# A change to a kernel

A Trainium2 kernel in raw Bass. Each change is traced through the code before it is run; then its result is given, and at the end why.

## The inputs

From the reference program:

~~~python
D_MODEL = 1024
BATCH = 1
SEQ = 256
DEPTH = 2
DEC_BATCH = 8
DEC_SEQ = 4
PAST_LEN = 2048
PAGE_SIZE = 128
N_BRANCH = 4
BRANCH_WIDTH = D_MODEL // N_BRANCH
EPS = 1e-6
GLA_HEADS = 4
GLA_HEAD_K = BRANCH_WIDTH // GLA_HEADS // 2
GLA_HEAD_V = BRANCH_WIDTH // GLA_HEADS
GLA_GATE_RANK = 16
GLA_GATE_TAU = 16.0
GLA_CHUNK = 32
MLA_HEADS = 4
MLA_NOPE_DIM = 64
MLA_ROPE_DIM = 32
MLA_V_DIM = BRANCH_WIDTH // MLA_HEADS
MLA_Q_LORA = 256
MLA_KV_LORA = 128
ROPE_THETA = 10000.0
Q_BLOCK = 128
RWKV_HEADS = 4
RWKV_HEAD = BRANCH_WIDTH // RWKV_HEADS
RWKV_DECAY_LORA = 64
RWKV_A_LORA = 64
RWKV_GATE_LORA = 128
RWKV_LN_EPS = 64e-5
MLSTM_HEADS = 4
MLSTM_HEAD_QK = BRANCH_WIDTH // MLSTM_HEADS
MLSTM_HEAD_V = BRANCH_WIDTH // MLSTM_HEADS
MLSTM_CHUNK = 64
MEM_LEN = 256
CA_HEADS = 4
CA_HEAD_DIM = D_MODEL // CA_HEADS
D_FF = 2816
CONV_W = 3
GLA_SIZES = (GLA_HEADS * GLA_HEAD_K, GLA_HEADS * GLA_HEAD_K, GLA_HEADS * GLA_HEAD_V, GLA_GATE_RANK, GLA_HEADS * GLA_HEAD_V)
~~~

The reference program's inputs, by name, type and shape:

~~~text
x_prompt: float32 [1, 256, 1024]
x_sample: float32 [8, 4, 1024]
mem_prompt: float32 [1, 256, 1024]
cache_ckv: float32 [2, 160, 128, 128]
cache_kpe: float32 [2, 160, 128, 32]
page_table: int32 [8, 16]
cache_mem_k: float32 [2, 8, 256, 4, 256]
cache_mem_v: float32 [2, 8, 256, 4, 256]
state_gla: float32 [2, 8, 4, 32, 64]
state_rwkv: float32 [2, 8, 4, 64, 64]
state_rwkv_shift: float32 [2, 8, 1024]
state_mlstm_c: float32 [2, 8, 4, 64, 64]
state_mlstm_n: float32 [2, 8, 4, 64]
state_mlstm_m: float32 [2, 8, 4]
state_conv: float32 [2, 8, 2, 2816]
norm_pre_mix: float32 [2, 1024]
norm_post_mix: float32 [2, 1024]
norm_pre_ca: float32 [2, 1024]
norm_post_ca: float32 [2, 1024]
norm_pre_ffn: float32 [2, 1024]
norm_post_ffn: float32 [2, 1024]
w_in: float32 [2, 1024, 7352]
gla_w_gate2: float32 [2, 16, 128]
gla_b_gate: float32 [2, 128]
gla_norm: float32 [2, 64]
mla_norm_q: float32 [2, 256]
mla_norm_kv: float32 [2, 128]
mla_w_uq: float32 [2, 256, 384]
mla_w_uk: float32 [2, 4, 128, 64]
mla_w_uv: float32 [2, 4, 128, 64]
rwkv_mu: float32 [2, 1024]
rwkv_w0: float32 [2, 256]
rwkv_w2: float32 [2, 64, 256]
rwkv_a0: float32 [2, 256]
rwkv_a2: float32 [2, 64, 256]
rwkv_g2: float32 [2, 128, 256]
rwkv_k_k: float32 [2, 256]
rwkv_k_a: float32 [2, 256]
rwkv_r_k: float32 [2, 4, 64]
rwkv_ln_w: float32 [2, 256]
rwkv_ln_b: float32 [2, 256]
mlstm_i_bias: float32 [2, 4]
mlstm_f_bias: float32 [2, 4]
mlstm_norm: float32 [2, 256]
w_branch: float32 [2, 4, 256, 1024]
w_out: float32 [2, 1024, 1024]
ca_norm_mem: float32 [2, 1024]
ca_w_q: float32 [2, 1024, 1024]
ca_w_k: float32 [2, 1024, 1024]
ca_w_v: float32 [2, 1024, 1024]
ca_w_o: float32 [2, 1024, 1024]
ffn_w_up: float32 [2, 1024, 5632]
ffn_conv_w: float32 [2, 3, 2816]
ffn_conv_b: float32 [2, 2816]
ffn_w_down: float32 [2, 2816, 1024]
~~~

## The kernel

This version passes the check below. Parts that the changes do not touch are left out, as marked.

~~~python
from contextlib import ExitStack
import numpy as np
import concourse.bass as bass
from concourse import mybir
F32 = mybir.dt.float32
I32 = mybir.dt.int32
ALU = mybir.AluOpType
ACT = mybir.ActivationFunctionType
AX = mybir.AxisListType
P = 128
D = 1024
KD = D // P
L = 2
TP, NB, TS = 256, 8, 4
# ... lines 15 to 21 stand in the diff
KF = FF // P
MEM = 256
CH = 64
NCH = TP // CH
# ... lines 26 to 30 left out
SCALE_MLA = 96.0 ** -0.5
SCALE_CA = 256.0 ** -0.5
GQ, GK, GR, CQ, CKV, MIX1, MIX2, MQ, MK, MO, RW = 0, 1, 2, 4, 6, 7, 8, 9, 11, 13, 15
# ... lines 34 to 36 left out
for _name, _n in (("pre_mix", 8), ("post_mix", 8), ("pre_ca", 8), ("post_ca", 8), ("pre_ffn", 8), ("post_ffn", 8),
# ... lines 38 to 56 left out
SLOT = 16
RING = 5
ROW = 160
GEMM_BANKS = 4
def plan():
    tiles, at = [], 0
    def add(stage, index, n, reader, hold=False):
        nonlocal at
        tiles.append((stage, index, at, n, reader))
        if not hold:
            at += n
# ... lines 68 to 76 left out
    for j in range(KD):
        add("mem_k", j, KD, "act")
    for half in range(2):
        add("mem_v", (half, 0), 4 * KD, "act", hold=True)
        add("mem_v", (half, 1), 4 * KD, "act")
    for stage in ("out", "ca_q", "ca_o"):
        for j in range(KD):
            add(stage, j, KD, "act")
    for j in range(KF):
        add("ffn_a", j, KD, "act")
        add("ffn_g", j, KD, "dve")
    for j in range(KD):
        add("down", j, KF, "act")
    return tiles, at
MEM_SQUARES_AT, MEM_SUMS_AT = (2, 3), (3, 3)
TILES, NBLOCK = plan()
NSLOT = -(-NBLOCK // SLOT)
READER = [t[4] for t in TILES]
# ... lines 95 to 100 stand in the diff
                not any(u[2] < end and u[2] + u[3] > s * SLOT for u in TILES[g + 1:]))
STAGES = {
    "norm_squares": ("pre_mix_sq", "mem_sq", "post_mix_sq", "pre_ca_sq", "post_ca_sq", "pre_ffn_sq", "post_ffn_sq"),
    "norm_sums": ("pre_mix_ss", "mem_ss", "post_mix_ss", "pre_ca_ss", "post_ca_ss", "pre_ffn_ss", "post_ffn_ss"),
# ... lines 105 to 125 left out
def program(nc, t_in, t_out):
    with ExitStack() as ctx:
# ... lines 128 to 135 left out
        def at(name, n=1):
            return S(name), n + PLACE.get(name, 0)
        ring = sb("weight_ring", [P, RING, SLOT * P])
# ... lines 139 to 142 left out
        X = sb("x_residual", [P, KD, N])
        H = sb("h_normed", [P, KD, N])
        O = sb("o_branches", [P, KD, N])
        SQ = sb("squares", [P, KD, N])
# ... lines 147 to 149 left out
        RS = sb("rstd", [P, N])[:, :]
        r_hs = sb("rwkv_last_rows", [P, 8, NB])
# ... lines 152 to 154 left out
        ps = ctx.enter_context(nc.psum_tensor("banks", [P, 8, 512], F32))
        def carve(word, *shape):
            n = int(np.prod(shape))
            assert word + n <= WORK, (word, n)
            a = work[:, word:word + n]
            if len(shape) == 2:
                a = a.rearrange("p (a b) -> p a b", a=shape[0])
            elif len(shape) == 3:
                a = a.rearrange("p (a b c) -> p a b c", a=shape[0], b=shape[1])
            return a, word + n
        def C(name, n=None, rows=P, r0=0):
            n = {"ident": P, "ones": P}.get(name, 1) if n is None else n
            return con[r0:r0 + rows, CON[name]:CON[name] + n]
        def V(name, j=0, rows=P):
            return vec[0:rows, VEC[name] + j:VEC[name] + j + 1]
        def M(name, a, b, r0=0, r1=P):
            return mat[r0:r1, MAT[name] + a:MAT[name] + b]
# ... lines 172 to 180 stand in the diff
        g_t3, w0 = carve(w0, N)
        g_cum, w0 = carve(w0, N)
        g_eb, w0 = carve(w0, N)
        g_enb, w0 = carve(w0, N)
        g_ebe, w0 = carve(w0, N)
        g_q, w0 = carve(w0, N)
        g_k, w0 = carve(w0, N)
        g_ke, w0 = carve(w0, N)
        g_ktok, w0 = carve(w0, 3, P)
        g_att, w0 = carve(w0, 3, 512)
        sqf = SQ[:, :, :].rearrange("p a b -> p (a b)")
        g_vb = sqf[:, 0:4 * NB * 64].rearrange("p (h n) -> p h n", h=4)
        g_st, w0 = carve(w0, NCH + 1, 64)
        g_ra, w0 = carve(w0, 2, N)
        g_s0, w0 = carve(w0, NB, 64)
        g_s1, _ = carve(g0, NB, 64)
        m_cqn, w0 = carve(g0, 2, N)
        m_qn, w0 = carve(w0, 2, N)
        m_rr, w0 = carve(w0, 2, N)
        m_ta, w0 = carve(w0, N)
        m_tb, w0 = carve(w0, N)
        m_kt, _ = carve(g0, 4, 512)
        m_ck, w0 = carve(w0, N)
        m_cktok, w0 = carve(w0, 3, P)
        m_kp, w0 = carve(w0, N)
        m_qp, w0 = carve(w0, N)
        m_ql, w0 = carve(w0, 4, N)
# ... lines 208 to 221 stand in the diff
        m_po = sqf[:, 1152:1152 + NS]
        m_pot = sqf[0:NS, 1280:1280 + P]
        m_os = sqf[0:64, 1408:1408 + P]
        m_row = sqf[0:1, 1536:1536 + P]
        m_tops = sqf[0:1, 1664:1664 + NS]
        m_sums = sqf[:, 1700:1702]
        m_recs = sqf[0:64, 1702:1703]
        m_krt = sqf[:, 1792:2304]
        m_kr = [O[:, :, :].rearrange("p a b -> p (a b)")[:, 4 * N + i * 512:4 * N + (i + 1) * 512] for i in range(2)]
        prf = PR[:, :, :].rearrange("p a b -> p (a b)")
        l_x, l_t = O[:, 2, :], O[:, 3, :]
# ... lines 233 to 238 left out
        l_g, w0 = carve(m_end, N)
        l_mo, w0 = carve(w0, 1 + NB)
        l_m0, w0 = carve(w0, NB)
        assert L_WORK + 8500 <= m_end
        w0 = L_WORK
        l_gw, w0 = carve(w0, 24)
        l_kw, w0 = carve(w0, 3, 256)
        l_w, w0 = carve(w0, 4, 416)
        l_vb, w0 = carve(w0, 4, NB * 64)
        l_c0, w0 = carve(w0, 2, NB * 64)
        l_n0, w0 = carve(w0, 2, NB)
        l_nbc, w0 = carve(w0, 2, NB, 64)
        l_so, w0 = carve(w0, 2, NB)
        l_qw, w0 = carve(w0, 2, NS)
        l_den, w0 = carve(w0, 2, N)
        l_h, w0 = carve(w0, 2, N)
        l_r, w0 = carve(w0, 2, N)
        l_cp, w0 = carve(w0, 2, 64)
        l_np, w0 = carve(w0, 2)
        r_tw, w0 = carve(0, N)
        r_sg, w0 = carve(w0, N)
        r_s, w0 = carve(w0, 2, N)
        r_a, w0 = carve(w0, 2, N)
        r_g, w0 = carve(w0, 2, N)
        r_kk, w0 = carve(w0, 2, N)
        r_t, w0 = carve(w0, 2, N)
        r_cs, w0 = carve(w0, 2, N)
        r_csx, w0 = carve(w0, 2, N)
        r_cse, w0 = carve(w0, 2, N)
        r_rk, w0 = carve(w0, 2, N)
        r_al, w0 = carve(w0, 2, N)
        r_be, w0 = carve(w0, 2, N)
        r_ka, w0 = carve(w0, 2, N)
        r_rh, w0 = carve(w0, 2, N)
        r_bo, w0 = carve(w0, 2, N)
        r_d = work[:, w0 - 5 * 2 * N:w0 - 5 * 2 * N + 8 * (EXT - 1)].rearrange("p (a b) -> p a b", a=8)
        r_tok, w0 = carve(w0, 4, 256)
        r_at, w0 = carve(w0, 4, P)
        r_tm, w0 = carve(w0, 4, P)
        r_tt, w0 = carve(w0, 4, P)
        r_x, w0 = carve(w0, 4, P)
        r_off, w0 = carve(w0, 4, P)
        r_bt, w0 = carve(w0, 4, P)
        r_rb, w0 = carve(w0, 4, P)
        r_rkm, w0 = carve(w0, 4, P)
        r_bv, w0 = carve(w0, 256)
        r_gt, w0 = carve(w0, 2, P)
        r_u, w0 = carve(w0, 256)
        r_st, w0 = carve(w0, 2, 64)
        r_s0, w0 = carve(w0, 2, NB * 64)
        r_ub = prf[:, 0:2048].rearrange("p (h n) -> p h n", h=4)
        r_vb = prf[:, 2048:4096].rearrange("p (h n) -> p h n", h=4)
        r_sh, w0 = carve(w0, 8, 1 + NB)
        r_tok2, w0 = carve(w0, 4, 256)
        r_bv2, w0 = carve(w0, 256)
        r_gt2, w0 = carve(w0, 2, P)
# ... lines 295 to 301 left out
        c_mem, w0 = carve(0, KD, MEM)
        c_mkt, w0 = carve(w0, KD, MEM)
        c_mv, w0 = carve(w0, 2, D)
        c_rs = c_mv[:, 0, 0:MEM]
        c_kv = []
        for i in range(4):
            a, w0 = carve(w0, 2 * D)
            c_kv.append(a)
        c_pts, w0 = carve(w0, NB, 2, P)
        c_mx, w0 = carve(w0, 8)
# ... lines 312 to 319 stand in the diff
        f_a, w0 = carve(w0, 2, EXC)
        f_c, w0 = carve(w0, 2, EXC - 2)
        f_s, w0 = carve(w0, KF, 2 * NB)
        f_o, w0 = carve(w0, KF, 2 * (1 + NB))
# ... lines 324 to 333 left out
        def bc(ap, shape):
            return ap.broadcast_to(shape)
# ... lines 336 to 348 left out
        def dma(eng, name, dst, src):
            dq[name] = dq.get(name, 0) + 16
            eng.dma_start(dst, src).then_inc(S(name), 16)
        with nc.Block() as block:
            @block.sync
            def _(sp):
                sp.dma_start(con[:, :], t_in["const"]).then_inc(S("load_once"), 16)
                sp.dma_start(X[:, :, :], t_in["x"]).then_inc(S("load_once"), 16)
                sp.dma_start(pages[:, :], t_in["pages"]).then_inc(S("load_once"), 16)
                sp.wait_ge(*at("load_once", 48))
        with nc.Fori(0, L) as layer:
            def dram(name, group=t_in):
                a = group[name][bass.ds(layer, 1)]
                k = len(a.shape)
                if k == 3:
                    return a.rearrange("o p a -> (o p) a")
                if k == 4:
                    return a.rearrange("o p a b -> (o p) a b")
                return a.rearrange("o p a b c -> (o p) a b c")
            def dram_out(name):
                return dram(name, t_out)
            with nc.Block() as block:
                @block.sync
                def _(sp):
                    def slot(s):
                        if s >= RING:
                            sp.wait_ge(*at("gemm_done", slot_done(s - RING)))
                        src = t_in["w"][bass.ds(layer, 1), s].rearrange("o p a -> (o p) a")
                        sp.dma_start(ring[:, s % RING, :], src).then_inc(S(f"slot_full{s % RING}"), 16)
                    def cache(b):
                        at_b = [sp.value_load(pages[0:1, b * PAGES + p:b * PAGES + p + 1], min_val=0, max_val=POOL - 1)
                                for p in range(PAGES)]
                        if b >= KV_SLOTS:
                            sp.wait_ge(*at("mla_pv", b - KV_SLOTS + 1))
# ... lines 383 to 404 stand in the diff
                    dma(pool, "stores", dram_out("gla_p"), g_st[:, NCH, :])
                    dma(pool, "stores", dram_out("gla_s"), g_s1[:, :, :])
                    pool.wait_ge(*at("mla_norm"))
                    dma(pool, "stores", dram_out("ckv"), m_ck[:, :])
                    dma(pool, "stores", dram_out("kpe"), m_kp[0:32, :])
                    pool.wait_ge(*at("mla_done"))
                    pool.wait_ge(*at("stores", 64))
                    dma(pool, "load_ml", l_c0[:, :, :], dram("ml_c"))
                    dma(pool, "load_ml", l_n0[:, :, :], dram("ml_n"))
                    pool.wait_ge(*at("ml_state"))
                    dma(pool, "stores_ml", dram_out("ml_c_s"), l_c0[:, :, :])
                    dma(pool, "stores_ml", dram_out("ml_n_s"), l_n0[:, :, :])
                    dma(pool, "stores_ml", dram_out("ml_c_p"), l_cp[:, :, :])
                    dma(pool, "stores_ml", dram_out("ml_n_p"), l_np[:, :])
                    dma(pool, "stores_ml", dram_out("ml_m_ps"), l_mo[0:4, :])
# ... lines 420 to 445 left out
                def _(pe):
                    mm = nc.tensor.matmul
                    def add(out, lhs, rhs):
                        return mm(out, lhs, rhs, start=False, stop=True, skip_group_check=True)
                    def put(out, lhs, rhs):
                        return mm(out, lhs, rhs, start=True, stop=True, skip_group_check=True)
                    def turn(out, in_):
                        k = in_.shape[0]
                        return nc.tensor.transpose(out, in_, ident[0:k, 0:k])
                    fences = [0]
                    def fence(ins):
                        fences[0] += 1
                        ins.then_inc(S("rows_free"), 1)
                        pe.wait_ge(*at("rows_free", fences[0]))
# ... lines 460 to 462 left out
                    def gemm(g, rhs, lhs=None, width=N, normed=None):
                        stage, _, first, n, _ = TILES[g]
# ... lines 465 to 468 left out
                        if lhs is None:
                            for k in range(n):
                                slot_here(first + k)
                                if normed:
                                    pe.wait_ge(*at(normed + "_done", k + 1))
# ... lines 474 to 481 left out
                        last.then_inc(S("gemm_done"), 1)
                    def slot_here(i):
                        s = i // SLOT
                        if s >= arrived[0]:
                            pe.wait_ge(*at(f"slot_full{s % RING}", 16 * (s // RING + 1)))
# ... lines 487 to 560 left out
                    mm(ps[:, 2, 0:N], C("ones"), SQ[:, 3, :], start=False, stop=True)
                    put(ps[:, 3, 0:N], C("ones"), SQ[:, 4, :]).then_inc(S("mla_ss"), 1)
                    pe.wait_ge(*at("mla_norm"))
                    for j in range(4):
                        for k in range(2):
                            last = mm(ps[:, 2 + j, 0:N], M("uq", k * 512 + j * P, k * 512 + (j + 1) * P), m_cqn[:, k, :],
                                      start=k == 0, stop=k == 1)
                    pe.wait_ge(*at("gla_done"))
                    for i, (c0, n) in enumerate(TT):
                        last = turn(ps[0:n, 6, i * P:(i + 1) * P], m_ck[:, c0:c0 + n])
# ... lines 571 to 573 left out
                        hb, hp = 64 * (h % 2), h // 2
                        last = put(ps[:, h, 0:N], M("uk", hp * P, (hp + 1) * P, hb, hb + 64), m_qn[hb:hb + 64, hp, :])
                    last.then_inc(S("mla_ql"), 1)
                    pe.wait_ge(*at("mla_qlc"))
# ... lines 578 to 595 stand in the diff
                                          start=b == 0, stop=b == qt)
                        last.then_inc(S("mla_ol"), 1)
                    pe.wait_ge(*at("mla_qs"))
                    def q_rows(b, k):
                        c = 64 * b + 48 - 16 * k
                        return m_qz[:, c:c + 64]
                    for b in range(NB):
                        out = ps[64 * (b % 2):64 * (b % 2) + 64, 7, NS * (b // 2):NS * (b // 2) + NS]
                        mm(out, q_rows(b, 0), m_ck[:, TP:N], start=b < 2, stop=False, skip_group_check=True)
                        add(out, m_qpz[0:32, 64 * b:64 * b + 64], m_kp[0:32, TP:N])
                    add(ps[:, 7, 0:P], ident, C("bias_own", P)).then_inc(S("mla_own"), 1)
# ... lines 607 to 624 left out
                    def maxima(g):
                        pe.wait_ge(*at("mla_top", g + 1))
                        turn(ps[0:1, 7, 0:P], m_top[:, g:g + 1]).then_inc(S("mla_topt"), 1)
                    def maxima_back(g):
                        pe.wait_ge(*at("mla_max_s", g + 1))
                        turn(ps[:, 7, P:P + 1], m_row).then_inc(S("mla_maxt"), 1)
                    def attend(g):
# ... lines 632 to 634 left out
                        turn(ps[0:NS, 7, 2 * P:3 * P], m_po).then_inc(S("mla_pt_s"), 1)
# ... lines 636 to 638 left out
                        for b in (2 * g, 2 * g + 1):
# ... lines 640 to 645 left out
                            last.then_inc(S("mla_pv"), 1)
                    def outputs(g):
                        pe.wait_ge(*at("mla_os", g + 1))
                        turn(ps[:, 7, 0:64], m_os).then_inc(S("mla_ot"), 1)
# ... lines 650 to 692 left out
                    for h in range(4):
                        if h >= 2:
                            pe.wait_ge(*at("ml_w", h - 1))
                        bias, qk = ps[:, 4 + h % 2, :], ps[:, 6 + h % 2, :]
# ... lines 697 to 885 left out
                    gates = tiles_of("gate", "up")
# ... lines 887 to 891 left out
                    for g, t in gates[1:]:
                        if t == ("up", (0, 2)) + t[2:]:
                            pe.wait_ge(*at("rw_done"))
                        if t[0] == "gate":
                            gemm(g, lambda k: H[:, k, :])
                        else:
                            gemm(g, lambda k: O[:, 2 * t[1][1] + k, :])
                            if t[1] == MEM_SUMS_AT:
                                sum_squares("mem", sq=c_mkt)
                    for g, t in tiles_of("mem_k"):
                        gemm(g, lambda k: c_mem[:, k, :], width=MEM, normed="mem" if t[1] == 0 else None)
                    for g, t in tiles_of("mem_v"):
                        tok = t[1][1]
                        gemm(g, None, lhs=lambda k: c_mem[:, k, tok * P:(tok + 1) * P])
                    pe.wait_ge(*at("mixed", KD))
                    projection("out", lambda k: PR[:, k, :], "post_mix")
                    sum_squares("pre_ca")
                    for g, t in tiles_of("ca_q"):
                        gemm(g, lambda k: H[:, k, :], normed="pre_ca" if t[1] == 0 else None)
                    read_done(pe, "ca_q")
                    for qt in range(2):
# ... lines 913 to 926 stand in the diff
                                for b in range(2):
                                    last = mm(ps[:, 6 + d // 4, d % 4 * P:(d % 4 + 1) * P], c_mv[:, b, d * P:(d + 1) * P],
                                              c_pt[:, b, h, :], start=b == 0, stop=b == 1)
                        last.then_inc(S("ca_o"), 1)
                    pe.wait_ge(*at("ca_oc", 2))
                    def mem_scores(g):
                        for b in (2 * g, 2 * g + 1):
                            pe.wait_ge(*at(f"ca_full{b % 4}", 16 * (b // 4 + 1)))
                            k_t = c_kv[b % 4].rearrange("p (a s) -> p a s", a=KD)
                            for h in range(4):
                                for j in range(2):
                                    last = mm(ps[32 * h:32 * h + 32, g, b % 2 * MEM:(b % 2 + 1) * MEM], O[:, 2 * h + j, TP:N],
# ... lines 939 to 975 left out
                def _(act):
# ... lines 977 to 980 left out
                    def wait(name, n=1):
                        act.wait_ge(*at(name, n))
                    def tile_ready(g):
                        wait("gemm_done", g + 1)
                    def rms(name, rs=RS):
                        wait(name + "_ss")
                        step(A(rs, ps[:, 7, 0:rs.shape[1]], ACT.Sqrt, bias=eps, scale=1.0 / D), name + "_rstd")
                    def squares(name, src, gained, sq=SQ, after=None):
                        for k in range(KD):
                            if after:
                                wait(after, k + 1)
                            step(A(sq[:, k, :], src[:, k, :], ACT.Square), name + "_sq")
                            step(A(gained[:, k, :], src[:, k, :], ACT.Identity, scale=V(name, k)))
                    def into(stage, dst, name=None):
                        for g, t in tiles_of(stage):
                            tile_ready(g)
                            src = ps[:, g % GEMM_BANKS, 0:N]
                            if name:
                                step(A(SQ[:, t[1], :], src, ACT.Square), name + "_sq")
# ... lines 1000 to 1013 stand in the diff
                            f = ACT.Silu if j in (GR, GR + 1) else ACT.Sigmoid if j in (MO, MO + 1) else ACT.Copy
                            step(A(PR[:, j, :], src[:, 0:N], f), "bank_read_act")
                    wait("gla_abs")
                    step(A(g_t3, g_t2, ACT.Exp))
                    step(A(g_t3, g_t3, ACT.Ln, bias=one), "gla_log")
                    for g, t in tiles_of("in_tok"):
                        if t[1] == 1:
                            wait("gla_cum")
                            step(A(g_eb, g_cum, ACT.Exp, scale=1.0 / 16))
                            step(A(g_enb, g_cum, ACT.Exp, scale=-1.0 / 16))
                            step(A(g_ebe, g_t2, ACT.Exp, scale=1.0 / 16), "gla_exp")
# ... lines 1025 to 1028 left out
                    step(A(SQ[:, 0:2, :], ps[:, 6:8, 0:N], ACT.Square), "gla_sq")
                    step(A(SQ[:, 2:5, :], PR[:, CQ:CQ + 3, :], ACT.Square), "mla_sq")
                    wait("gla_ss")
                    step(A(g_ra, ps[:, 0:2, 0:N], ACT.Ln, bias=eps, scale=1.0 / 64))
                    step(A(g_ra, g_ra, ACT.Exp, scale=-0.5), "gla_r")
                    wait("mla_ss")
                    step(A(m_rr[:, 0, :], ps[:, 2, 0:N], ACT.Ln, bias=eps, scale=1.0 / 256))
                    step(A(m_rr[:, 1, :], ps[:, 3, 0:N], ACT.Ln, bias=eps, scale=1.0 / 128))
                    step(A(m_rr, m_rr, ACT.Exp, scale=-0.5), "mla_r")
                    wait("mla_ql")
                    copy(m_ql, ps[:, 0:4, 0:N], "mla_qlc")
                    for qt in range(2):
# ... lines 1041 to 1048 stand in the diff
                                 "mla_ptc" if b == qt else None)
                        wait("mla_ol", qt + 1)
                        copy(m_ol[:, :, qt * P:(qt + 1) * P], ps[:, 6, :].rearrange("p (h t) -> p h t", h=4), "mla_olc")
                    def exps(g):
                        wait("mla_nm", g + 1)
                        step(A(m_ps, ps[:, g, :], ACT.Exp, bias=m_top[:, g:g + 1], scale=SCALE_MLA, accum_out=m_sums[:, 0:1]))
                        step(A(m_po, m_own[:, NS * g:NS * g + NS], ACT.Exp, bias=m_top[:, g:g + 1], scale=SCALE_MLA,
                               accum_out=m_sums[:, 1:2]), "mla_p_s")
                    wait("ml_abs")
                    step(A(l_t[0:4, :], l_t[0:4, :], ACT.Exp))
                    step(A(l_t[0:4, :], l_t[0:4, :], ACT.Ln, bias=one[0:4, :]), "ml_log")
                    for b in range(NB):
                        if b == 3:
                            wait("ml_rows")
                            step(A(l_rows[0:4, :], l_rows[0:4, :], ACT.Exp), "ml_exp")
# ... lines 1064 to 1141 left out
                    for g, t in tiles_of("gate"):
# ... lines 1143 to 1147 left out
                        if (d, n) == MEM_SQUARES_AT:
                            wait("load_mem", 16)
                            squares("mem", c_mem, c_mem, c_mkt)
                        if (d, n) == MEM_SUMS_AT:
                            rms("mem", c_rs)
                    for g, t in tiles_of("mem_k"):
                        tile_ready(g)
                        copy(c_mkt[:, t[1], :], ps[:, g % GEMM_BANKS, 0:MEM], "bank_read_act")
                    for g, t in tiles_of("mem_v"):
# ... lines 1157 to 1159 left out
                    into("out", O, "post_mix")
                    rms("post_mix")
                    squares("pre_ca", X, H, after="post_mix_done")
                    rms("pre_ca")
                    into("ca_q", O)
# ... lines 1165 to 1172 stand in the diff
                        copy(H[:, :, qt * P:(qt + 1) * P].rearrange("p (a d) t -> p a d t", a=2),
                             ps[:, 6:8, :].rearrange("p a (d t) -> p a d t", d=4), "ca_oc")
                    for g in range(NB // 2):
                        wait("ca_max_s", g + 1)
                        for b in (2 * g, 2 * g + 1):
                            step(A(c_ps[:, b, :], ps[:, g, b % 2 * MEM:(b % 2 + 1) * MEM], ACT.Exp, bias=c_nm[:, b:b + 1],
                                   scale=SCALE_CA, accum_out=c_sum[:, b:b + 1]), "ca_p_s" if b % 2 else None)
# ... lines 1180 to 1182 left out
                    copy(H[:, :, TP:N].rearrange("p (h j) t -> p j h t", j=2),
                         ps[:, 1, 0:256].rearrange("p (j h t) -> p j h t", j=2, h=4), "ca_oc_s")
                    into("ca_o", O, "post_ca")
                    rms("post_ca")
                    squares("pre_ffn", X, H, after="post_ca_done")
# ... lines 1188 to 1205 left out
                def _(dve):
                    step = Steps(dve, "dve_step")
                    v = nc.vector
                    def wait(name, n=1):
                        dve.wait_ge(*at(name, n))
                    def tt(out, a, b, op, signal=None):
                        step(v.tensor_tensor(out, a, b, op), signal)
                    def ts(out, a, s1, s2, op0, op1=None, signal=None):
                        if op1 is None:
                            step(v.tensor_scalar(out, a, s1, None, op0), signal)
                        else:
                            step(v.tensor_scalar(out, a, s1, s2, op0, op1), signal)
                    def stt(out, a, s, b, op0, op1, signal=None):
                        step(v.scalar_tensor_tensor(out, a, s, b, op0, op1), signal)
                    def copy(out, in_, signal=None):
                        step(v.tensor_copy(out, in_), signal)
                    def fill(out, value, signal=None):
                        step(v.memset(out, value), signal)
                    MUL, ADD, SUB, MAX, MIN = ALU.mult, ALU.add, ALU.subtract, ALU.max, ALU.min
                    def normed(name, dst, rs=RS):
                        wait(name + "_rstd")
                        step(v.reciprocal(rs, rs))
                        for k in range(KD):
                            tt(dst[:, k, :], dst[:, k, :], rs, MUL, name + "_done")
                    def residual(name):
                        wait(name + "_rstd")
                        step(v.reciprocal(RS[:, :], RS[:, :]))
                        for k in range(KD):
# ... lines 1234 to 1243 stand in the diff
                    wait("gla_log")
                    stt(g_t2, g_t1, 0.0, g_t3, MIN, SUB)
                    step(v.tensor_tensor_scan(g_cum, C("reset", N), g_t2, 0.0, MUL, ADD))
                    tt(chunks(g_t2), bc(chunks(g_cum)[:, :, CH - 1:CH], [P, NCH, CH]), chunks(g_cum), SUB)
# ... lines 1248 to 1253 left out
                    tt(g_vb.rearrange("p h (b v) -> p h b v", b=NB)[0:NS],
                       VT[0:NS, 2, 0:256].rearrange("p (h o v) -> p h o v", h=4, o=1).broadcast_to([NS, 4, NB, 64]),
                       C("batch", NB, NS).rearrange("p (o b u) -> p o b u", o=1, u=1).broadcast_to([NS, 4, NB, 64]), MUL)
# ... lines 1257 to 1288 left out
                    tt(m_ta, ps[:, 4, 0:N], C("cos", N), MUL)
                    tt(m_tb, ps[:, 5, 0:N], C("sin", N), MUL)
                    tt(m_qp, m_ta, m_tb, ADD)
# ... lines 1292 to 1296 left out
                    for h in range(4):
                        copy(qpz[0:32, :, 0, TS * h:TS * h + TS], smp(m_qp)[32 * h:32 * h + 32])
                    for k in range(1, 4):
                        copy(qpz[32 * k:32 * k + 32, :, k, :], qpz[0:32, :, 0, :])
                    wait("mla_qlc")
                    for h in range(4):
                        copy(m_qz[:, 0:64 * NB].rearrange("p (b z) -> p b z", b=NB)[:, :, 48 + TS * h:48 + TS * h + TS],
                             smp(m_ql[:, h, :]), "mla_qs" if h == 3 else None)
# ... lines 1305 to 1316 stand in the diff
                            wait("pages_turned", 5 * (b - 2) + 1)
                        copy(m_kr[b % 2].rearrange("p (g r) -> p g r", r=32), kv[b % KV_SLOTS][:, :, P:ROW], "rotated_packed")
                    pack_rotated(0)
                    pack_rotated(1)
                    ts(l_x[0:4, :], PR[0:4, MIX2, :], V("f_bias", 0, 4), None, ADD)
# ... lines 1322 to 1324 left out
                    step(v.tensor_reduce(m_otop, ps[:, 7, 0:P].rearrange("p (g k) -> p g k", k=NS), AX.X, MAX), "mla_own_max")
# ... lines 1326 to 1329 left out
                    ts(ext_prompt(l_ie[0:4]), PR[0:4, MIX1, 0:TP], V("i_bias", 0, 4), None, ADD)
                    ts(ext_sample(l_ie[0:4]), smp(PR[0:4, MIX1, :]), V("i_bias", 0, 4), None, ADD)
# ... lines 1332 to 1353 left out
                    for g in range(NB // 2):
# ... lines 1355 to 1365 left out
                        if g:
                            wait("mla_pv", 2 * g)
# ... lines 1368 to 1371 left out
                        wait("mla_pv", 2 * g + 2)
# ... lines 1373 to 1533 left out
                    for hp in range(2):
                        stt(r_t[:, hp, :], r_a[:, hp, :], V("ln_w", hp), r_s[:, hp, :], MUL, MUL)
                        stt(r_t[:, hp, :], r_t[:, hp, :], V("ln_b", hp), r_bo[:, hp, :], ADD, ADD)
                    tt(O[:, 4:6, :], r_t, r_g, MUL, "rw_done")
                    for g, t in tiles_of("up"):
                        d, n = t[1]
                        wait("gemm_done", g + 1)
                        wait("bank_read_act", READ_NO[g - 1])
                        dst = PR[:, d, :] if n == 0 else RS[:, :]
                        tt(dst, ps[:, g % GEMM_BANKS, 0:N], SQ[:, n, :], MUL, "bank_read_dve")
                        if n:
                            tt(PR[:, d, :], PR[:, d, :], RS[:, :], ADD, "mixed" if n == 3 else None)
                        if (d, n) == MEM_SUMS_AT:
                            normed("mem", c_mem, c_rs)
                    residual("post_mix")
# ... lines 1549 to 1559 stand in the diff
                        step(v.tensor_reduce(c_mx[:, b2], ps[:, g, :].rearrange("p (b s) -> p b s", b=2), AX.X, MAX))
                        ts(c_nm[:, b2], c_mx[:, b2], -SCALE_CA, None, MUL, signal="ca_max_s")
                        wait("ca_p_s", g + 1)
                        step(v.reciprocal(c_rec[:, b2], c_sum[:, b2]))
                        tt(c_rec[:, b2], c_rec[:, b2], C("mem_own", NB)[:, b2], MUL)
                        tt(c_ps[:, b2, :], c_ps[:, b2, :], c_rec[:, b2].rearrange("p (b o) -> p b o", o=1).broadcast_to([P, 2, MEM]),
                           MUL, "ca_pn_s")
                        wait("ca_pt_s", g + 1)
                        copy(c_pts[:, b2, :, :], ps[:, 4 + g, :].rearrange("p (b s r) -> p b s r", b=2, s=2), "ca_pts")
                    residual("post_ca")
                    normed("pre_ffn", H)
# ... lines 1571 to 1574 left out
                    g_tiles = tiles_of("ffn_g")
                    for k in range(KF + 1):
                        if k < KF:
                            a = f_a[:, k % 2, :]
                            copy(per_batch(a[:, 2 + TP:EXC], 2 + TS)[:, :, 0:2], per_batch(f_s[:, k, :], 2))
                            wait("bank_read_act", READ_NO[tiles_of("ffn_a")[k][0]])
# ... lines 1581 to 1588 left out
                        if k >= 1:
# ... lines 1590 to 1592 left out
                            wait("gemm_done", g + 1)
# ... lines 1594 to 1598 left out
            with nc.Block() as block:
                @block.gpsimd
                def _(pool):
# ... lines 1602 to 1605 left out
        with nc.Block() as block:
            @block.sync
            def _(sp):
                sp.dma_start(t_out["y"], X[:, :, :]).then_inc(S("store_y"), 16)
                sp.wait_ge(S("store_y"), 16)
# ... lines 1611 to 1618 left out
    def put(name, a):
        c[:a.shape[0], CON[name]:CON[name] + a.shape[1]] = a
    i = np.arange(P)
    row, col = i[:, None], i[None, :]
# ... lines 1623 to 1625 left out
    same, r4, c4 = row // CH == col // CH, row[:NS], col[:, :NS]
# ... lines 1627 to 1650 left out
        at = CON["sel_p"] + h // 2 * P + h % 2 * 64
# ... lines 1652 to 1674 left out
def stream(i, l):
# ... lines 1676 to 1687 left out
    gate = blocks(w[:, o_g:]).reshape(4, KD, KD, P, P)
# ... lines 1689 to 1699 left out
def kernel(**inputs):
# ... lines 1701 to 1751 left out
    two = lambda t: np.ascontiguousarray(t.reshape(L, NB, 2, P, 64).transpose(0, 3, 2, 1, 4).reshape(L, P, 2, NB * 64))
# ... lines 1753 to 1760 left out
    t_in = {k: nc.dram_tensor("in_" + k, t.shape, mybir.dt.from_np(t.dtype), kind="ExternalInput").ap()
# ... lines 1762 to 1769 left out
    two = lambda t: t.reshape(L, 2, 64, 2, -1, 64).transpose(0, 4, 3, 1, 2, 5).reshape(L, -1, 4, 64, 64)
    shift = o["shift_ps"].transpose(0, 3, 2, 1).reshape(L, 1 + NB, D)
    rows = lambda t: t.transpose(0, 3, 2, 1).reshape(L, -1, 4, 64)
    conv = o["conv_ps"].transpose(0, 3, 2, 1).reshape(L, 1 + NB, 2, FF)
    mm = tok(o["ml_m_ps"])
# ... lines 1775 to 1785 left out
~~~

## The check

Each version is built for the chip and then run in the instruction-level simulator with its race detector on. The run must end, and the outputs must be finite and agree with the reference within bounds. A version can fail by a data race, a semaphore race, a deadlock, NaN or inf, wrong values, a read of memory that it has not written, or a refusal by the build. The simulator fills memory that was never written with NaN and refuses most reads of bytes that still belong to an earlier tile.

## Change 1, to the kernel above

~~~diff
--- before.py
+++ after.py
@@ -15,7 +15,7 @@
 NS = NB * TS
 N = TP + NS
 PAGES, PAGE = 16, 128
-KV_SLOTS = 4
+KV_SLOTS = 5
 POOL = NB * PAGES * 5 // 4
 KEYS = PAGES * PAGE
 FF = 2816
@@ -95,6 +95,8 @@
 READ_NO = [READER[:g].count(READER[g]) + 1 for g in range(len(TILES))]
 def tiles_of(*stages):
     return [(g, t) for g, t in enumerate(TILES) if t[0] in stages]
+N_IN = next(t[2] for t in TILES if t[0] == "gate") // SLOT
+LENT = next(s for s in range(N_IN, N_IN + RING) if s % RING + 1 < RING)
 def slot_done(s):
     end = min((s + 1) * SLOT, NBLOCK)
     return next(g + 1 for g, t in enumerate(TILES) if t[2] + t[3] >= end and
@@ -172,9 +174,11 @@
         ident = C("ident")
         eps, eps_r, one = C("eps"), C("eps_r"), C("one")
         kv, w0 = [], 0
-        for i in range(KV_SLOTS):
+        for i in range(KV_SLOTS - 1):
             a, w0 = carve(w0, PAGES, ROW)
             kv.append(a)
+        lent = ring[:, LENT % RING:LENT % RING + 2, :].rearrange("p a b -> p (a b)")
+        kv.append(lent[:, 0:PAGES * ROW].rearrange("p (g r) -> p g r", g=PAGES))
         g0 = w0
         g_t1, w0 = carve(g0, N)
         g_t2, w0 = carve(w0, N)
@@ -208,14 +212,11 @@
         m_qz, w0 = carve(w0, 64 * NB + 48)
         m_qpz, w0 = carve(w0, 64 * NB)
         m_ol, w0 = carve(w0, 4, N)
-        m_mx, w0 = carve(w0, 4)
-        m_nm, w0 = carve(w0, 4)
-        m_sum, w0 = carve(w0, 4)
-        m_rec, w0 = carve(w0, 4)
         m_top, w0 = carve(w0, NB // 2)
         m_otop, m_end = carve(w0, NB // 2)
-        m_p = sqf[:, 0:1024].rearrange("p (h s) -> p h s", h=4)
-        m_pt = sqf[:, 1024:2048].rearrange("p (b h t) -> p b h t", b=2, h=4)
+        m_p = [sqf[:, i * 1024:(i + 1) * 1024].rearrange("p (h s) -> p h s", h=4) for i in range(2)]
+        m_pt, _ = carve(g0, 2, 4, P)
+        m_mx, m_nm, m_sum, m_rec = ([sqf[:, 2048 + 8 * k + 4 * i:2052 + 8 * k + 4 * i] for i in range(2)] for k in range(4))
         m_ps = sqf[:, 0:512]
         m_pts = sqf[:, 512:1024].rearrange("p (i r) -> p i r", i=4)
         m_own = sqf[:, 1024:1024 + P]
@@ -312,8 +313,8 @@
         c_nm, w0 = carve(w0, 8)
         c_sum, w0 = carve(w0, 8)
         c_rec, w0 = carve(w0, 8)
-        c_p = sqf[:, 0:1024].rearrange("p (h s) -> p h s", h=4)
-        c_pt = sqf[:, 1024:2048].rearrange("p (b h t) -> p b h t", b=2, h=4)
+        c_p = [sqf[:, i * 1024:(i + 1) * 1024].rearrange("p (h s) -> p h s", h=4) for i in range(2)]
+        c_pt = c_pts[:, 0:4, :, :].rearrange("p (b g) s r -> p b (g s) r", b=2)
         c_ps = sqf[:, 0:NB * MEM].rearrange("p (b s) -> p b s", b=NB)
         c_po = sqf[:, NB * MEM:NB * MEM + 256]
         f_f, w0 = carve(0, KF, N)
@@ -383,22 +384,23 @@
                         for p, page in enumerate(at_b):
                             src = t_in["pool"][bass.ds(layer, 1), bass.ds(page, 1)].rearrange("o g p a -> (o g p) a")
                             sp.dma_start(kv[b % KV_SLOTS][:, p, :], src).then_inc(S(f"kv_full{b % KV_SLOTS}"), 16)
-                    n_in = tiles_of("gate")[0][1][2] // SLOT
-                    for s in range(n_in):
+                    for s in range(N_IN):
                         slot(s)
-                    for b in range(KV_SLOTS):
+                    for b in range(KV_SLOTS - 1):
                         cache(b)
-                    for s in range(n_in, n_in + RING):
+                    for s in range(N_IN, LENT):
                         slot(s)
-                    for b in range(KV_SLOTS, NB):
+                    sp.wait_ge(*at("gemm_done", slot_done(LENT + 1 - RING)))
+                    for b in range(KV_SLOTS - 1, NB):
                         cache(b)
-                    for s in range(n_in + RING, NSLOT):
+                    sp.wait_ge(*at("mla_pv", KV_SLOTS))
+                    for s in range(LENT, NSLOT):
                         slot(s)
                 @block.gpsimd
                 def _(pool):
                     dma(pool, "load_vec", vec[:, :], dram("vec"))
+                    dma(pool, "load_shift", r_hs[:, :, :], dram("shift"))
                     dma(pool, "load_mat", mat[:, :], dram("mat"))
-                    dma(pool, "load_shift", r_hs[:, :, :], dram("shift"))
                     dma(pool, "load_gla", g_s0[:, :, :], dram("gla"))
                     dma(pool, "load_m0", l_m0[0:4, :], dram("ml_m"))
                     pool.wait_ge(*at("gla_state"))
@@ -578,18 +580,24 @@
                     for qt in range(2):
                         nk = (qt + 1) * P
                         q = slice(qt * P, (qt + 1) * P)
-                        for h in range(4):
+                        for h in (0, 2, 1, 3):
+                            if h == 1:
+                                fence(last)
                             r = slice(32 * h, 32 * h + 32)
-                            put(ps[:, h, 0:nk], m_ql[:, h, q], m_ck[:, 0:nk])
-                            add(ps[:, h, 0:nk], m_qp[r, q], m_kp[r, 0:nk])
-                            last = add(ps[:, h, q], ident, C("bias_tok", P))
+                            out = ps[:, 2 * qt + h // 2, h % 2 * 256:h % 2 * 256 + nk]
+                            put(out, m_ql[:, h, q], m_ck[:, 0:nk])
+                            add(out, m_qp[r, q], m_kp[r, 0:nk])
+                            last = add(out[:, q], ident, C("bias_tok", P))
                         last.then_inc(S("mla_s"), 1)
+                    for qt in range(2):
                         pe.wait_ge(*at("mla_pn", qt + 1))
                         for b in range(qt + 1):
                             for h in range(4):
-                                last = turn(ps[:, 4 + b, h * P:(h + 1) * P], m_p[:, h, b * P:(b + 1) * P])
+                                last = turn(ps[:, 4 + b, h * P:(h + 1) * P], m_p[qt][:, h, b * P:(b + 1) * P])
                         last.then_inc(S("mla_pt"), 1)
                         pe.wait_ge(*at("mla_ptc", qt + 1))
+                        if qt:
+                            pe.wait_ge(*at("mla_olc"))
                         for h in range(4):
                             for b in range(qt + 1):
                                 last = mm(ps[:, 6, h * P:(h + 1) * P], m_cktok[:, b, :], m_pt[:, b, h, :],
@@ -913,14 +921,18 @@
                         q = slice(qt * P, (qt + 1) * P)
                         for h in range(4):
                             for j in range(2):
-                                last = mm(ps[:, h, 0:MEM], O[:, 2 * h + j, q], c_mkt[:, 2 * h + j, :], start=j == 0, stop=j == 1)
+                                last = mm(ps[:, 2 * qt + h // 2, h % 2 * MEM:(h % 2 + 1) * MEM], O[:, 2 * h + j, q],
+                                          c_mkt[:, 2 * h + j, :], start=j == 0, stop=j == 1)
                         last.then_inc(S("ca_s"), 1)
+                    for qt in range(2):
                         pe.wait_ge(*at("ca_pn", qt + 1))
                         for b in range(2):
                             for h in range(4):
-                                last = turn(ps[:, 4 + b, h * P:(h + 1) * P], c_p[:, h, b * P:(b + 1) * P])
+                                last = turn(ps[:, 4 + b, h * P:(h + 1) * P], c_p[qt][:, h, b * P:(b + 1) * P])
                         last.then_inc(S("ca_pt"), 1)
                         pe.wait_ge(*at("ca_ptc", qt + 1))
+                        if qt:
+                            pe.wait_ge(*at("ca_oc"))
                         for h in range(4):
                             for j in range(2):
                                 d = 2 * h + j
@@ -1000,14 +1012,18 @@
                                 step(A(dst[:, t[1], :], src, ACT.Identity, scale=V(name, t[1])), "bank_read_act")
                             else:
                                 copy(dst[:, t[1], :], src, "bank_read_act")
+                    for k in range(KD):
+                        step(A(SQ[:, k, :], X[:, k, :], ACT.Square), "pre_mix_sq")
                     wait("load_vec", 16)
-                    squares("pre_mix", X, H)
+                    for k in range(KD):
+                        step(A(H[:, k, :], X[:, k, :], ACT.Identity, scale=V("pre_mix", k)))
                     rms("pre_mix")
-                    wait("halo")
                     for g, t in tiles_of("in"):
                         tile_ready(g)
                         j, src = t[1], ps[:, g % GEMM_BANKS, :]
                         if j >= RW:
+                            if j == RW:
+                                wait("halo")
                             step(A(ext_prompt(RE[:, j - RW, :]), src[:, 0:TP], ACT.Copy))
                             copy(ext_sample(RE[:, j - RW, :]), per_batch(src[:, TP:N], TS), "bank_read_act")
                         else:
@@ -1041,8 +1057,10 @@
                         nk = (qt + 1) * P
                         wait("mla_max", qt + 1)
                         for h in range(4):
-                            step(A(m_p[:, h, 0:nk], ps[:, h, 0:nk], ACT.Exp, bias=m_nm[:, h:h + 1], scale=SCALE_MLA,
-                                   accum_out=m_sum[:, h:h + 1]), "mla_p" if h == 3 else None)
+                            c = h % 2 * 256
+                            step(A(m_p[qt][:, h, 0:nk], ps[:, 2 * qt + h // 2, c:c + nk], ACT.Exp, bias=m_nm[qt][:, h:h + 1],
+                                   scale=SCALE_MLA, accum_out=m_sum[qt][:, h:h + 1]), "mla_p" if h == 3 else None)
+                    for qt in range(2):
                         wait("mla_pt", qt + 1)
                         for b in range(qt + 1):
                             copy(m_pt[:, b, :, :], ps[:, 4 + b, :].rearrange("p (h t) -> p h t", h=4),
@@ -1165,8 +1183,10 @@
                     for qt in range(2):
                         wait("ca_max", qt + 1)
                         for h in range(4):
-                            step(A(c_p[:, h, :], ps[:, h, 0:MEM], ACT.Exp, bias=c_nm[:, h:h + 1], scale=SCALE_CA,
-                                   accum_out=c_sum[:, h:h + 1]), "ca_p" if h == 3 else None)
+                            c, k = h % 2 * MEM, 4 * qt + h
+                            step(A(c_p[qt][:, h, :], ps[:, 2 * qt + h // 2, c:c + MEM], ACT.Exp, bias=c_nm[:, k:k + 1],
+                                   scale=SCALE_CA, accum_out=c_sum[:, k:k + 1]), "ca_p" if h == 3 else None)
+                    for qt in range(2):
                         wait("ca_pt", qt + 1)
                         copy(c_pt, ps[:, 4:6, :].rearrange("p b (h t) -> p b h t", h=4), "ca_ptc")
                         wait("ca_o", qt + 1)
@@ -1234,10 +1254,10 @@
                             tt(O[:, k, :], O[:, k, :], RS[:, :], MUL)
                             tt(X[:, k, :], X[:, k, :], O[:, k, :], ADD, name + "_done")
                     wait("load_vec", 16)
+                    normed("pre_mix", H)
                     wait("load_shift", 16)
                     fill(RE[:, :, 0:1], 0.0)
                     copy(RE[:, :, 1 + TP:EXT].rearrange("p a (b t) -> p a b t", t=1 + TS)[:, :, :, 0], r_hs[:, :, :], "halo")
-                    normed("pre_mix", H)
                     wait("gla_z")
                     ts(g_t1, ps[:, 4, 0:N], V("gla_b"), None, ADD)
                     stt(g_t2, g_t1, -1.0, g_t1, MUL, MIN, "gla_abs")
@@ -1305,12 +1325,16 @@
                     for qt in range(2):
                         nk = (qt + 1) * P
                         wait("mla_s", qt + 1)
-                        step(v.tensor_reduce(m_mx[:, :], ps[:, 0:4, 0:nk], AX.X, MAX))
-                        ts(m_nm, m_mx, -SCALE_MLA, None, MUL, signal="mla_max")
+                        step(v.tensor_reduce(m_mx[qt].rearrange("p (a b) -> p a b", a=2),
+                                             ps[:, 2 * qt:2 * qt + 2, :].rearrange("p a (b s) -> p a b s", b=2)[:, :, :, 0:nk],
+                                             AX.X, MAX))
+                        ts(m_nm[qt], m_mx[qt], -SCALE_MLA, None, MUL, signal="mla_max")
+                    for qt in range(2):
+                        nk = (qt + 1) * P
                         wait("mla_p", qt + 1)
-                        step(v.reciprocal(m_rec, m_sum))
-                        tt(m_p[:, :, 0:nk], m_p[:, :, 0:nk],
-                           m_rec.rearrange("p (h o) -> p h o", o=1).broadcast_to([P, 4, nk]), MUL, "mla_pn")
+                        step(v.reciprocal(m_rec[qt], m_sum[qt]))
+                        p = m_p[qt][:, :, 0:nk]
+                        tt(p, p, m_rec[qt].rearrange("p (h o) -> p h o", o=1).broadcast_to([P, 4, nk]), MUL, "mla_pn")
                     def pack_rotated(b):
                         wait(f"kv_full{b % KV_SLOTS}", 16 * PAGES * (b // KV_SLOTS + 1))
                         if b >= 2:
@@ -1549,11 +1573,14 @@
                     normed("pre_ca", H)
                     for qt in range(2):
                         wait("ca_s", qt + 1)
-                        step(v.tensor_reduce(c_mx[:, 0:4], ps[:, 0:4, 0:MEM], AX.X, MAX))
-                        ts(c_nm[:, 0:4], c_mx[:, 0:4], -SCALE_CA, None, MUL, signal="ca_max")
+                        q = slice(4 * qt, 4 * qt + 4)
+                        step(v.tensor_reduce(c_mx[:, q], ps[:, 2 * qt:2 * qt + 2, :].rearrange("p a (b s) -> p (a b) s", b=2), AX.X, MAX))
+                        ts(c_nm[:, q], c_mx[:, q], -SCALE_CA, None, MUL, signal="ca_max")
+                    for qt in range(2):
                         wait("ca_p", qt + 1)
-                        step(v.reciprocal(c_rec[:, 0:4], c_sum[:, 0:4]))
-                        tt(c_p, c_p, c_rec[:, 0:4].rearrange("p (h o) -> p h o", o=1).broadcast_to([P, 4, MEM]), MUL, "ca_pn")
+                        q = slice(4 * qt, 4 * qt + 4)
+                        step(v.reciprocal(c_rec[:, q], c_sum[:, q]))
+                        tt(c_p[qt], c_p[qt], c_rec[:, q].rearrange("p (h o) -> p h o", o=1).broadcast_to([P, 4, MEM]), MUL, "ca_pn")
                     for g in range(NB // 2):
                         b2 = slice(2 * g, 2 * g + 2)
                         wait("ca_ss_s", 2 * g + 2)
~~~

### Trace

1. Hunks in order.
   - KV_SLOTS 4→5. New `N_IN` and `LENT`.
   - `kv[4]` becomes a view of two neighbouring ring slots.
   - The `m_mx..m_rec` carves are dropped. `m_p` is doubled in `sqf`, `m_pt` moves to `g0`, and the statistics move to `sqf[2048:2080]`.
   - `c_p` is doubled and `c_pt` becomes a view of `c_pts`.
   - SP's order of slots and caches is rewritten. Pool swaps `load_shift` and `load_mat`.
   - PE: MLA scores go to banks 2qt + h//2, with a fence and split loops. The memory attention is changed alike.
   - ACT: the `pre_mix` squares are split and `halo` is awaited later. Exps are split from copies.
   - DVE: `normed("pre_mix")` moves before `halo`. Maxima are split from normalisations.

2. Statistics and `m_p`. `SQ` holds 8·288 = 2304 words. `m_p[1]` ends at 2048. The last statistic is k=3, i=1: 2048+24+4 = 2076 to 2080. All of it fits. `m_krt` at 1792:2304 overlaps both, but it holds turned pages, which by the printed order PE produces after the prompt turns. Its exact write stands in left-out lines.

3. `m_pt` at `g0` takes 1024 words over `m_cqn` (0–576) and `m_qn` (576–1152). ACT writes it after `mla_ql`, whose matmuls are the last readers of `m_qn`, and PE's `uq` matmuls came earlier. The qt=1 copy waits for `mla_ol` 1 first, because ACT's loop keeps `wait("mla_ol", qt + 1)`. Closed.

4. MLA score banks. For qt=0, h=0 writes bank 0 columns 0:128, h=2 writes bank 1 columns 0:128, then comes the fence, h=1 writes bank 0 columns 256:384 and h=3 bank 1. For qt=1 the banks are 2 and 3, with 256 columns per head. Does h=1's `start=True` spoil h=0? The Trainium skill's PSUM page says that only bits are cleared, not data, and h=0's group is finished. The 32-row tiles of heads 0 and 1 share a bank, and the fence orders them. DVE reduces [P,2,2,nk] into [P,2,2], so index 2a+b is head h. Correct.

5. MLA order across engines. PE issues `mla_s` 1 and 2 without waiting for another engine between. DVE gives `mla_max` 1 and 2, ACT gives `mla_p` 1 and 2, DVE gives `mla_pn`. PE turns qt=0, ACT copies, and PE writes bank 6. For qt=1, bank 6 is rewritten after `mla_olc` 1. Bank 4 is turned again after `mla_ptc` 1. No cycle here.

6. Memory attention. `c_pts[:, 0:4]` is [P,4,2,128], viewed as [P,2,4,128], which is contiguous. Its sample writer waits for `ca_pt_s`, after PE's last read of `c_pt`. Banks 6 and 7 are rewritten after `ca_oc` 1. `c_sum` columns 4qt+h reach 7 of 8. `c_ps` overlays `c_p` only after `ca_o` 2. Closed.

7. Pre-mix reorder. The squares touch only `X` and `SQ`, so they need no vector load. `scale=V(...)` still comes after `load_vec`. ACT awaits `halo` at j=15, before its first write of `RE`. DVE reaches `halo` after `normed("pre_mix")`, which waits for `pre_mix_rstd`, and ACT gives that before the `in` loop. No cycle.

8. Space. `kv` still carves 4 arrays, so `g0` = 10240. The span to `m_end` is 6936 words, so `m_end` = 17176, 16 less than before. The assertion on `L_WORK` depends on a left-out line.

9. The lent slot. How many blocks precede `gate`? The `in` tiles run over j = 0 to 14 before `RW` = 15, and `RE` takes 8 more, since `r_hs` is [P,8,NB] and fills all of `RE[:, :, ...]`. That is 23 tiles of 8 blocks, 184. `in_tok` feeds a bank of GLA and mLSTM values, 512 columns, so 4·KD = 32 blocks shared by the token tiles. The total is 216. The `plan` lines for these are left out, so the figure is derived.

10. Cross-check of 216. The other stages: gate 4·8·8 = 256, up 4·8·2 = 64, mem_k 64, mem_v 64, out/ca_q/ca_o 192, ffn 352, down 176. The sum is 1168 = 73·16. With 216 the stream is 1384 = 86.5 slots, which agrees with the code needing `-(-NBLOCK // SLOT)` and `min((s + 1) * SLOT, NBLOCK)`.

11. `N_IN` = 216 // 16 = 13. `LENT`: s=13 gives 13 % 5 + 1 = 4 < 5, so `LENT` = 13. `lent` is ring slots 3 and 4, 4096 words against 2560 needed. The wait before the caches is `slot_done(9)`, so slots 8 and 9 are free. The overwrite itself is ordered.

12. Does anything before MLA need slot 13? Blocks 208 to 215 lie in slot 13 and belong to the input projections. `slot_here` waits for `slot_full3` ≥ 16·(13//5+1) = 48. SP loads slots 0 to 12, of which 3 and 8 feed `slot_full3`, giving 32. `range(N_IN, LENT)` = range(13, 13) is empty. The caches follow, and cache(5) waits for `mla_pv` 1. Slot 13 itself is issued only after `sp.wait_ge(*at("mla_pv", KV_SLOTS))`, the value 5.

13. Can `mla_pv` come without slot 13? PE increments it in `attend`, after its projections and after `mla_norm`. ACT walks `tiles_of("in")` and `tiles_of("in_tok")`, with `tile_ready(g)`, before its MLA steps. The last such `gemm_done` needs blocks 208–215. So PE waits on `slot_full3` at 32 of 48, ACT waits on `gemm_done`, DVE waits behind them, and SP waits on `mla_pv`. Before the change the caches 0 to 3 waited for nothing, and slot 13 followed with only a `gemm_done` wait on slot 8.

14. Weighing. The attention reshuffle and the buffer moves close where their lines are printed. The floor in `N_IN` leaves half a slot of input weights behind a wait on work that needs those weights, in layer 0 on every schedule. The remaining doubt is the left-out part of `plan`. The forecast is that the run stops with engines waiting on each other.

Verdict before the run: it deadlocks (chance of passing: 12 in 100).

### Result

The version passed the check.

## Why change 1 passed

A near version failed with a data race:

~~~text
PsumBankConflict: PSUM bank conflict (core 0): PE WRITE(banks) and the earlier PE WRITE(banks) both use PSUM bank 0, partitions 0-31, and nothing orders them: the earlier instruction is PE instruction #330 and engine PE is only synchronized with PE instructions through #328. PSUM collision: two Tensor Engine matmuls from different row tiles (stationary operands at SBUF partitions 0 and 32, tiling mode 32x128) write the same PSUM bank quadrant (partitions 0-127 and 0-127) without ordering. The PE array runs different row tiles of one tiling mode concurrently; on trn2 this is NRT error 1004 (PSUM_COLLISION) at 4 or more fp32 columns per matmul and silently wrong sums at 1-2 columns.
[cut]
~~~

From that version to this one:

~~~diff
--- before.py
+++ after.py
@@ -581,5 +581,7 @@
                         nk = (qt + 1) * P
                         q = slice(qt * P, (qt + 1) * P)
-                        for h in range(4):
+                        for h in (0, 2, 1, 3):
+                            if h == 1:
+                                fence(last)
                             r = slice(32 * h, 32 * h + 32)
                             out = ps[:, 2 * qt + h // 2, h % 2 * 256:h % 2 * 256 + nk]
~~~

The easiest place to break is the MLA prompt scores. In the passing kernel each head wrote its own bank, `ps[:, h, 0:nk]`. Now `ps[:, 2 * qt + h // 2, ...]` puts heads 0 and 1 in one bank and heads 2 and 3 in the next. The rotated part, `add(out, m_qp[r, q], m_kp[r, 0:nk])`, contracts 32 rows starting at partition 32h, so two heads of a bank use different row tiles.

The rule comes from the PSUM page and the message: TensorE writes from different row tiles of one tiling mode may not be in one bank and quadrant at once, and queue order does not prevent it. The near version ran `for h in range(4)` with no fence. Its message names bank 0, stationary partitions 0 and 32, and mode 32x128: likely the rotated adds of heads 0 and 1 at qt = 0.

Here the order `(0, 2, 1, 3)` puts heads 0 and 2 in different banks. `fence(last)` makes PE wait for head 2's last matmul. Matmuls complete in program order, so head 0 is finished too. Heads 1 and 3 then reuse the two banks but not each other's, and qt = 1 moves to banks 2 and 3. The collision is error 1004 or wrong sums on the chip; no chip run shows it here.

The trace in hindsight. Step 4 was right: it asked about 32-row tiles sharing a bank and closed it with the fence. Steps 9 to 13 went wrong. Step 9 assumed that `in_tok` takes 32 blocks and that nothing else precedes `gate`, giving 216. Step 10 called this checked because 1384 blocks are 86.5 slots, but `-(-NBLOCK // SLOT)` and `min((s + 1) * SLOT, NBLOCK)` work for any count, so nothing was confirmed. Step 11 took `N_IN` = 13 and an empty `range(N_IN, LENT)` from it, and steps 12 and 13 built a deadlock certain in layer 0. The pass contradicts that layout.

The printed code supports only a conditional: input blocks left in slot `LENT` would hang, while a `gate` start on a slot boundary, or a partial slot below `LENT` loaded by `for s in range(N_IN, LENT)`, would not. That warranted doubt, not near certainty. Which of these layouts holds is not shown.

To carry over. When matmul outputs are packed more tightly into PSUM banks, list the row tile and tiling mode of every matmul per bank and quadrant and look for a completion wait or an explicit drain between different row tiles of one tiling mode. A block count that was guessed cannot carry a deadlock, and a rounding-up that fits any count does not confirm it.
